# A change to a kernel

A Trainium2 kernel in raw Bass. Each change is traced through the code before it is run; then its result is given, and at the end why.

## The inputs

From the reference program:

~~~python
D_MODEL = 1024
BATCH = 1
SEQ = 512
DEPTH = 2
N_MIXERS = 2
N_A_LAYERS = (DEPTH + 1) // 2
N_B_LAYERS = DEPTH // 2
HEAD_DIM = 64
ATTN_SCALE = HEAD_DIM ** -0.5
A_DILATED = ((128, 1), (512, 4), (2048, 16))
A_N_GROUPS = 3
A_HEADS_PER_GROUP = D_MODEL // HEAD_DIM
A_HEADS = A_N_GROUPS * A_HEADS_PER_GROUP
A_GROUP_WIDTH = A_HEADS_PER_GROUP * HEAD_DIM
A_IN_COLS = A_N_GROUPS * 3 * A_GROUP_WIDTH
B_HEADS = D_MODEL // HEAD_DIM
B_WIDTH = B_HEADS * HEAD_DIM
B_IN_COLS = 3 * B_WIDTH + B_HEADS
Q_BLOCK = 128
REL_BUCKETS = 32
REL_MAX_DIST = 2048
N_GROUPS = 4
EXPERTS_PER_GROUP = 4
N_EXPERTS = N_GROUPS * EXPERTS_PER_GROUP
EXPERT_FF = D_MODEL // 4
TOP_K_IN_GROUP = 2
EPS = 1e-6
NEG_INF = -1e30
DEPTH_2 = 1
SSM_WIDTH = D_MODEL // 2
SSM_GROUP_SIZE = 16
SSM_GROUPS = SSM_WIDTH // SSM_GROUP_SIZE
SSM_STATE = 64
DT_MIN = 1e-3
DT_MAX = 1e-1
POOL_WIDTH = D_MODEL // 2
POOL_WINDOWS = (2, 4, 8, 16)
POOL_GROUPS = len(POOL_WINDOWS)
_drawn_inputs = setup_inputs
def setup_inputs(seed=0):
    out = dict(first_inputs(seed))
    for name, value in second_inputs(seed + 1).items():
        if name != "x":
            out[name + "_2"] = value
    return out
def setup_inputs(seed=0):
    import zlib
    import numpy as np
    out = dict(_drawn_inputs(seed))
    spreads = {}
    factors = {'norm_mix': 8.0,
     'norm_ffn': 4.099,
     'rel_bias': 4.679,
     'a_q_norm': 8.0,
     'a_k_norm': 8.0,
     'b_f_bias': 8.0,
     'b_q_norm': 8.0,
     'b_k_norm': 8.0,
     'router_group_b': 8.0,
     'router_expert_b': 8.0,
     'b_in_2': 40.01,
     'ssm_log_dt_2': 46.904,
     'ssm_lam_re_2': 64.0,
     'ssm_lam_im_2': 44.152,
     'ssm_b_re_2': 62.744,
     'ssm_b_im_2': 64.0,
     'ssm_c_re_2': 62.552,
     'ssm_c_im_2': 63.672,
     'ssm_b_glu_2': 64.0,
     'norm_g_2': 8.0,
     'ssm_d_2': 2.771,
     'ssm_w_glu_2': 7.877,
     'pool_scale_2': 8.0}
    for name, (base, spread) in spreads.items():
        noise = np.random.default_rng([zlib.crc32(name.encode()), seed]).standard_normal(out[name].shape)
        drawn = base * np.exp(spread * noise) if base else spread * noise
        out[name] = __import__('jax').numpy.asarray(drawn.astype(out[name].dtype))
    for name, factor in factors.items():
        out[name] = (out[name] * factor).astype(out[name].dtype)
    return out
~~~

## The kernel

This version passes the check below. Parts that the changes do not touch are left out, as marked.

~~~python
from contextlib import ExitStack
import numpy as np
import concourse.bass as bass
from concourse import mybir
F32 = mybir.dt.float32
F32R = mybir.dt.float32r
ALU = mybir.AluOpType
ACT = mybir.ActivationFunctionType
AX = mybir.AxisListType.X
P = 128
SEQ = 512
D = 1024
KT = D // P
# ... lines 14 to 16 left out
PAIRS = HEADS // 2
GROUPS = 3
DILATION = (1, 4, 16)
N_EXP = 16
EPG = 4
FF = D // 4
EPS = 1e-6
# ... lines 24 to 27 left out
ARENA = 23616
# ... lines 29 to 31 left out
SG = 32
SC = 16
SP_ = 64
ST = SG * SP_ // P
CH = 8
NCH = SEQ // CH
ADA_AFTER = ((1, 1, 0), (2, 1, 1), (2, 1, 1))
POOL_WINDOWS = (2, 4, 8, 16)
COLS = {}
def _columns():
    at = 0
# ... lines 43 to 50 left out
def weight_order():
    order = [("w_ada0", n) for n in range(16)]
# ... lines 53 to 60 left out
    def moe(layer):
        def expert(e):
            return [(f"w_{x}{layer}", 2 * e + n) for n in range(2) for x in ("gate", "up")]
        found = []
        for e in range(N_EXP):
            found += expert(e)
            if e % EPG == 0 and e:
                found += [(f"w_down{layer}", KT * (e // EPG - 1) + n) for n in range(KT)]
        return found + [(f"w_down{layer}", KT * 3 + n) for n in range(KT)]
    order += moe(0)
# ... lines 71 to 78 stand in the diff
    def __init__(self, sem):
        self.sem, self.count, self.steps, self.reached = sem, 0, [], {}
    def wait(self, marks):
        for mark in marks:
            if mark is None:
                continue
            sem, value = mark
            if self.reached.get(sem.name, 0) < value:
                self.reached[sem.name] = value
                self.steps.append((None, (sem, value), {}, None))
    def do(self, instruction, *args, after=(), signal=True, **kw):
        self.wait(after)
        if not signal:
            self.steps.append((instruction, args, kw, None))
            return None
        self.count += 1
        self.steps.append((instruction, args, kw, (self.sem, 1)))
        return (self.sem, self.count)
    def last(self):
        return (self.sem, self.count) if self.count else None
    def play(self, engine):
        for instruction, args, kw, inc in self.steps:
# ... lines 101 to 104 left out
            else:
                instruction(*args, **kw).then_inc(*inc)
class Rotation:
    def __init__(self, tiles):
        self.tiles, self.users, self.n = tiles, [[] for _ in tiles], -1
    def take(self):
        self.n += 1
        i = self.n % len(self.tiles)
        users, self.users[i] = self.users[i], []
        return i, self.tiles[i], users
    def used(self, i, *marks):
        self.users[i] += marks
def build(nc, a, out):
    ctx = ExitStack()
    with ctx:
        def sb(name, shape, dt=F32):
            return ctx.enter_context(nc.sbuf_tensor(name, shape, dt))
        def sem(name):
            return ctx.enter_context(nc.semaphore(name))
        bank = [ctx.enter_context(nc.psum_tensor(f"bank{i}", [P, 512], F32)) for i in range(8)]
        pe, act, dve, pool = (Lane(sem(f"{n}_done")) for n in ("pe", "act", "dve", "pool"))
        sp = Lane(sem("sp_unused"))
        V, S, T, G = nc.vector, nc.scalar, nc.tensor, nc.gpsimd
        dma_count = {}
        def dma(lane, engine, dst, src, s, after=()):
            lane.wait(after)
            dma_count[s.name] = dma_count.get(s.name, 0) + 16
            lane.steps.append((engine.dma_start, (dst, src), {}, (s, 16)))
            return (s, dma_count[s.name])
        def everything():
            return [lane.last() for lane in (pe, act, dve, pool)]
        def phase():
            marks = everything()
            for lane in (pe, act, dve, pool):
                lane.wait(marks)
        mul, add, sub = ALU.mult, ALU.add, ALU.subtract
        x = sb("x", [P, KT, SEQ])
        h_high = sb("h_high", [P, KT, SEQ], F32R)
        h_low = sb("h_low", [P, KT, SEQ], F32R)
# ... lines 144 to 146 left out
        slot_sem = [sem(f"slot{i}_loaded") for i in range(SLOTS)]
# ... lines 148 to 154 left out
        eps = sb("eps", [P, 1])
        gain = sb("gain", [P, 4])
        rs = sb("rs", [P, SEQ])
# ... lines 158 to 161 left out
        edge = sb("edge", [P, 4, 16])
        sq = Rotation([sb(f"sq{i}", [P, SEQ]) for i in range(2)])
        vals = Rotation([sb(f"val{i}", [P, SEQ]) for i in range(2)])
        arena = sb("arena", [P, ARENA])
        arena_at = nc.sbuf_base - 4 * ARENA
# ... lines 167 to 173 left out
        def cut(at, shape):
            n = int(np.prod(shape))
            assert at + n <= ARENA, (at, n)
            names = "abcd"[:len(shape)]
            v = arena[:, at:at + n]
            if len(shape) > 1:
                v = v.rearrange(f"p ({' '.join(names)}) -> p {' '.join(names)}",
                                **{k: s for k, s in zip(names, shape)})
            return v
        def col(name, i=0, n=1):
            return cols[:, COLS[name][0] + i:COLS[name][0] + i + n]
        s_cols, s_const, s_x, s_bias, s_scratch, s_out = (sem(n) for n in (
            "columns_loaded", "constants_loaded", "x_loaded", "bias_rows", "scratch_moved", "out_stored"))
        cols_in = dma(sp, nc.sync, cols[:, :], a["cols"], s_cols)
        for dst, src in ((ident, "ident"), (halves, "halves"), (ones, "ones")):
# ... lines 189 to 191 left out
        order = weight_order()
# ... lines 193 to 229 left out
        def matmuls(steps, after):
            pe.wait(after)
            for n, (o, w, m, start, stop) in enumerate(steps):
                mark = pe.do(T.matmul, o, w, m, start=start, stop=stop, signal=n == len(steps) - 1)
            return mark
        def transposes(steps, after):
            pe.wait(after)
            for n, (o, i) in enumerate(steps):
                mark = pe.do(T.transpose, o, i, ident[:i.shape[0], :i.shape[0]], signal=n == len(steps) - 1)
            return mark
        class Unit:
# ... lines 241 to 249 left out
            def times(self, o, moving, after=(), cols=range(KT), first=True, last=True, final=True):
                pe.wait([self.ready, *after])
                steps = []
                for n, k in enumerate(cols):
                    high, low, mark = moving(n)
                    pe.wait([mark])
# ... lines 256 to 265 left out
        def halve(value, high, low, after, dst_free=(), engine=None):
            m = act.do(S.activation, high, value, ACT.Copy, after=[*after, *dst_free])
            lane, e = engine or (dve, V)
            return lane.do(e.tensor_tensor, low, value, high.bitcast(F32), sub, after=[m, *dst_free])
        eps_set = dve.do(V.memset, eps[:, :], EPS)
# ... lines 271 to 280 left out
        def ada_unit(layer, unit, banks, products=ada_prod, multiplier=(pool, G)):
# ... lines 282 to 315 left out
        def inverse_root(width, summed):
            logged = act.do(S.activation, rs[:, :], bank[2][:, :], ACT.Ln, bias=eps[:, :],
                            scale=1.0 / width, after=[summed, eps_set, *rs_free])
            norm_free[:] = [logged]
            return act.do(S.activation, rs[:, :], rs[:, :], ACT.Exp, scale=-0.5, after=[logged])
        def ln_and_exp():
            act.do(S.preload_act_table_set, "natural_log_exp_and_others", signal=False)
        class Norm:
            def __init__(self):
                self.waiting, self.n = None, 0
            def feed(self, k, mark):
                i, tile, users = sq.take()
                squared = act.do(S.activation, tile[:, :], x[:, k, :], ACT.Square, after=[mark, *users])
                self.sum_up()
                self.waiting = (i, tile, squared)
            def sum_up(self):
                if self.waiting:
                    i, tile, squared = self.waiting
                    self.summed = matmuls([(bank[2][:, :], ones[:, :], tile[:, :], self.n == 0,
                                            self.n == KT - 1)], [squared, const_in, *norm_free])
                    sq.used(i, self.summed)
                    self.n += 1
# ... lines 338 to 346 stand in the diff
                    split_next()
                found = []
# ... lines 349 to 363 left out
        norm_free, rs_free = [], []
# ... lines 365 to 581 left out
                def step(*args, after=()):
                    return dve.do(V.tensor_tensor, *args, after=[dve.last(), *after])
# ... lines 584 to 680 left out
        def project_out(name, x_gate, src, banks, started=()):
# ... lines 682 to 698 left out
        but2 = [bank[i] for i in (0, 1, 3, 4, 5, 6, 7)]
# ... lines 700 to 704 left out
        for dst, src in ((onehot, "onehot"), (masked, "masked"), (rel, "rel_bias")):
# ... lines 706 to 720 left out
        s_table = sem("bias_tile_loaded")
        sums = Norm()
# ... lines 723 to 733 left out
        stored = dma(pool, G, diag_dram, diag, s_bias, [diag_done])
# ... lines 735 to 741 left out
        src, started = attend(0, [(g, f) for f in range(PAIRS) for g in range(GROUPS)], h_in, more_ada)
        attended = everything()
        sums = project_out("w_out0", lambda n: mod[:, 0, 16 + n:17 + n], src, Rotation(but01), started)
# ... lines 745 to 751 stand in the diff
            first = cut(at + 180, [4])
            lg = cut(at + 192, [TB, 20])
            small = {n: cut(at + 272 + 16 * i, [TB, 4]) for i, n in enumerate(
                ("ge", "oh", "es", "oh1", "oh2", "tmp"))}
            one = {n: cut(at + 400 + 4 * i, [TB]) for i, n in enumerate(
                ("gmax", "gsum", "gw", "best", "m1", "m2", "w1", "w2"))}
            quad = cut(at + 448, [TB, 4, 4])
# ... lines 759 to 765 stand in the diff
                router_in = dma(pool, G, dst, src, s_router, attended)
            h_in = modulated(layer, 1, "norm_ffn", sums, [router_in])
# ... lines 768 to 770 left out
            def router_logits():
                pe.wait([rl])
                for k in range(KT):
                    high, low, mark = h_in[k]
                    pe.wait([mark])
# ... lines 776 to 842 left out
            def gated(e, parts):
# ... lines 844 to 849 left out
                for n, (si, st, m) in enumerate(parts):
                    m = dve.do(V.tensor_tensor, st, st, rb[:, :], mul, after=[spread_, m])
                    banks.used(ri, m)
                    high, low = (t[side][:, at + n, :] for t in (hid_high, hid_low))
# ... lines 854 to 856 left out
            def down(q):
                for n in range(KT):
# ... lines 859 to 861 left out
                    m = dve.do(V.scalar_tensor_tensor, x[:, n, :], b[:, :], mod[:, layer, 40 + n:41 + n],
                               x[:, n, :], mul, add, after=[done])
# ... lines 864 to 869 stand in the diff
                first_ = products(e, 0)
                if e == 0:
# ... lines 872 to 877 stand in the diff
                if e == 1:
# ... lines 879 to 886 stand in the diff
            return sums
        sums = moe(0, sums)
        s_f = sem("forget_loaded")
# ... lines 890 to 894 left out
        def forget():
            i, b, users = tr_banks.take()
            pe.wait([f_in, *users])
            for k in range(KT):
                high, low, mark = h_in[k]
                pe.wait([mark])
# ... lines 901 to 940 left out
                    decay_rows(4 + 4 * (c == 0) * (n == 1) + 8 * (c == 1) * (n == 1) + e)
# ... lines 942 to 981 stand in the diff
            c(V.scalar_tensor_tensor, par["r"], par["k"], -c1, par["ang"], mul, add)
# ... lines 983 to 1025 stand in the diff
            c(V.tensor_tensor, ca_re[:, :, n, :], t16a, t16b, sub)
# ... lines 1027 to 1050 stand in the diff
                    s_, rows = g // 2, slice(SP_ * (g % 2), SP_ * (g % 2) + SP_)
                    o = b[0:SC, P * j:P * j + P]
# ... lines 1053 to 1076 stand in the diff
            src = b[:, :]
            if permuted:
                src = src.rearrange("p (c i) -> p i c", i=CH)
                dst = dst.rearrange("p (i c) -> p i c", i=CH)
# ... lines 1081 to 1158 stand in the diff
                    g = 2 * sx + e
                    rows = slice(SP_ * e, SP_ * e + SP_)
                    o = b[:, NCH * s_:NCH * s_ + NCH]
                    steps.append((o, toep[:, g, :], u_chunks[:, g, :], True, False))
                    steps.append((o, ca_re[rows, sx, 1:, :].rearrange("p n c -> p (n c)"),
# ... lines 1164 to 1231 stand in the diff
            for j in range(2):
                i, b, users = banks2.take()
                done = unit.times(b[:, :], lambda k: ya_in[k], users, range(4 * j, 4 * j + 4),
                                  final=j == 1)
                m = act.do(S.activation, ta[:, 2 * u + j, :], b[:, :], ACT.Sigmoid,
# ... lines 1237 to 1254 stand in the diff
            for name, src, gate in (("w_branch_a", ya_in, ga), ("w_branch_b", yb_in, gb)):
                unit = Unit(name, u)
                for j in range(2):
                    n = 2 * u + j
# ... lines 1259 to 1265 stand in the diff
                n = 2 * u + j
                m = pool.do(G.tensor_tensor, ga[:, n, :], ga[:, n, :], gb[:, n, :], add,
                            after=[done_u["w_branch_a", j], done_u["w_branch_b", j]])
                m = halve(ga[:, n, :], merged_high[:, n, :], merged_low[:, n, :], [m])
                merged.append((merged_high[:, n, :], merged_low[:, n, :], m))
        sums = project_out("w_out2", None, lambda k: merged[k], Rotation(but2))
        inverse = sums.scale()
        for k in range(KT):
            m = dve.do(V.scalar_tensor_tensor, x[:, k, :], x[:, k, :], col("final_g", k), rs[:, :],
                       mul, mul, after=[inverse])
            stored = dma(act, S, out[:, k, :], x[:, k, :], s_out, [m])
        act.wait([stored, x_in])
        block = ctx.enter_context(nc.Block())
        @block.sync
        def _(engine):
            sp.play(engine)
        @block.tensor
        def _(engine):
            pe.play(engine)
        @block.scalar
        def _(engine):
# ... lines 1287 to 1346 left out
    edge = np.ones((P, 4, 16), np.float32)
    for n, win in enumerate(POOL_WINDOWS):
# ... lines 1349 to 1351 left out
    for layer in range(2):
# ... lines 1353 to 1384 left out
    for name, shape in (("diag_scratch", [16, 704]), ("tap_scratch", [SC, SG, P]),
                        ("u_scratch", [P, 4, CH, NCH]), ("y_scratch", [P, SG, NCH])):
# ... lines 1387 to 1392 left out
~~~

## The check

Each version is built for the chip and then run in the instruction-level simulator with its race detector on. The run must end, and the outputs must be finite and agree with the reference within bounds. A version can fail by a data race, a semaphore race, a deadlock, NaN or inf, wrong values, a read of memory that it has not written, or a refusal by the build. The simulator fills memory that was never written with NaN and refuses most reads of bytes that still belong to an earlier tile. The race detector takes semaphore waits and drains, with what follows from them, as order. Queue order serves between TensorE's matmuls and transposes, except in the row-tile case below; on another engine it does not order a compute instruction's write after an earlier compute instruction's read, whatever the distance. It also counts as data races, when nothing orders them, two engines on one PSUM bank and 32-partition quadrant, reads included; two matmuls from different row tiles of one tiling mode into one bank and quadrant; and two Pool instructions in which different Q7 cores both read or both write the same 16 partitions, the cores being counted from each operand's start partition. A wait on an engine's compute instruction covers its earlier compute instructions. Most reads of SBUF or PSUM bytes last written under another tensor's name are refused, padding included.

## Change 1, to the kernel above

~~~diff
--- before.py
+++ after.py
@@ -71,8 +71,9 @@
     order += [("w_in1", c * PAIRS + f) for f in range(PAIRS) for c in range(3)]
     order += [("w_out1", n) for n in range(KT)]
     order += moe(1)
-    order += [("w_in2", n) for n in range(32)]
+    order += [("w_in2", n) for n in (*range(8), *range(12, 16), *range(8, 12), *range(16, 26))]
     order += [("w_glu", n) for n in range(2)]
+    order += [("w_in2", n) for n in range(26, 32)]
     order += [(name, n) for n in range(4) for name in ("w_branch_a", "w_branch_b")]
     return order + [("w_out2", n) for n in range(KT)]
 class Lane:
@@ -338,9 +339,11 @@
                     self.waiting = None
             def scale(self):
                 self.sum_up()
-                ln_and_exp()
                 assert self.n == KT
-                return inverse_root(D, self.summed)
+                rooted = act.do(S.activation, rs[:, :], bank[2][:, :], ACT.Sqrt, bias=eps[:, :],
+                                scale=1.0 / D, after=[self.summed, eps_set, *rs_free])
+                norm_free[:] = [rooted]
+                return dve.do(V.reciprocal, rs[:, :], rs[:, :], after=[rooted])
             def apply(self, weight, shift, after, h_free=()):
                 inverse = self.scale()
                 while split_n[1] - sum(x is not None for x in splits[:used_n[0]]) < 2:
@@ -745,7 +748,7 @@
         w_router_high = sb("w_router_high", [P, KT, 20], F32R)
         w_router_low = sb("w_router_low", [P, KT, 20], F32R)
         moe_done = []
-        def moe(layer, sums, beside=()):
+        def moe(layer, sums, beside=lambda turn_, banks: None):
             at = 0
             router_w = cut(at, [KT, 20])
             router_b = cut(at + 160, [20])
@@ -759,7 +762,7 @@
             gates = cut(at + 512, [TB, N_EXP])
             gate_t = cut(at + 576, [SEQ])[0:16, :]
             router_rows = cut(at + 1088, [SEQ])[0:20, :]
-            silu = Rotation([cut(at + 1600 + 512 * i, [SEQ]) for i in range(6)])
+            silu = Rotation([cut(at + 1600 + 512 * i, [SEQ]) for i in range(5)])
             s_router = sem(f"router{layer}_loaded")
             for dst, src in ((router_w, a[f"w_router{layer}"]), (router_b, a[f"b_router{layer}"]),
                              (first, a["first"])):
@@ -864,6 +867,7 @@
                     banks.used(i, m)
                     if q == 3:
                         sums.feed(n, m)
+                        beside(2 * N_EXP + n, banks)
                 hid_free[q % 2] = [done]
             parts = {}
             for e in range(N_EXP):
@@ -872,6 +876,7 @@
                     logits_in = router_logits()
                 if e > 1:
                     gated(e - 1, parts.pop(e - 1))
+                beside(2 * e, banks)
                 parts[e] = [first_, products(e, 1)]
                 if e == 0:
                     gates_ready[0] = route(logits_in)
@@ -879,8 +884,7 @@
                     gated(0, parts.pop(0))
                 if e % EPG == 0 and e:
                     down(e // EPG - 1)
-                for work in beside:
-                    work(e)
+                beside(2 * e + 1, banks)
             gated(N_EXP - 1, parts.pop(N_EXP - 1))
             down(3)
             moe_done[:] = everything()
@@ -942,40 +946,50 @@
         src, started = attend(1, [(0, f) for f in range(PAIRS)], h_in, more_decay)
         attended = everything()
         sums = project_out("w_out1", lambda n: mod[:, 1, 16 + n:17 + n], src, Rotation(but01), started)
-        sums = moe(1, sums)
-        phase()
-        at = [0]
-        def take(*shape):
-            v = cut(at[0], list(shape))
-            at[0] += int(np.prod(shape))
-            return v
-        ua, za, ub, zb = (take(4, SEQ) for _ in range(4))
-        ga, gb = cut(8192, [8, SEQ]), cut(12288, [8, SEQ])
-        ca_re, ca_im = take(ST, 9, SC), take(ST, 9, SC)
-        toep = take(SG, P)
-        bt = toep.rearrange("p (r s) n -> p r s n", r=2)
-        bt_re, bt_im = bt[:, 0], bt[:, 1]
-        par = {n: take(ST) for n in ("dt", "mag", "ang", "k", "r", "cos", "sin", "are", "aim", "den",
-                                     "nre", "t1", "t2", "cre", "cim", "half_pi", "mag8")}
-        pw_re, pw_im = take(9, ST), take(9, ST)
-        work = at[0]
-        s_ssm = sem("ssm_loaded")
-        bre_t, bim_t, cre_t, cim_t = (take(ST, SC) for _ in range(4))
-        for dst, src in ((bre_t, "b_re"), (bim_t, "b_im"), (cre_t, "c_re"), (cim_t, "c_im")):
-            ssm_in = dma(pool, G, dst, a[src], s_ssm)
+        def placed(at, *shapes):
+            found = []
+            for shape in shapes:
+                found.append(cut(at, list(shape)))
+                at += int(np.prod(shape))
+            return found
+        names = ("dt", "mag", "ang", "k", "r", "cos", "sin", "are", "aim", "den", "nre", "t1", "t2", "cre",
+                 "cim", "mag8")
+        par = dict(zip(names, placed(4160, *[(ST,)] * len(names))))
+        pw_re, pw_im = placed(4432, (9, ST), (9, ST))
+        bb_re, bb_im, cre_t, cim_t, bre_t, bim_t = placed(4720, *[(ST, SC)] * 6)
+        ba_re, ba_im = placed(6720, *[(ST, CH, SC)] * 2)
+        ca_re, ca_im = placed(10816, *[(ST, 9, SC)] * 2)
+        t16a, t16b = placed(1088, *[(ST, SC)] * 2)
+        taps = cut(0, [SG, P])[0:16, :]
+        s_ssm, s_taps = sem("ssm_loaded"), sem("taps_moved")
+        tap_dram = a["tap_scratch"]
+        lre, lim = col("lam_re", 0, ST), col("lam_im", 0, ST)
         def c(fn, *args, after=(), **kw):
             return dve.do(fn, *args, after=[dve.last(), *after], **kw)
-        m = act.do(S.activation, par["dt"], col("log_dt", 0, ST), ACT.Exp)
-        c(V.tensor_tensor, par["mag"], par["dt"], col("lam_re", 0, ST), mul, after=[m])
-        m = c(V.tensor_tensor, par["ang"], par["dt"], col("lam_im", 0, ST), mul)
-        mag_done = act.do(S.activation, par["mag"], par["mag"], ACT.Exp, after=[m])
+        def cmul(out_re, out_im, xre, xim, yre, yim, t1, t2):
+            c(V.tensor_tensor, t1, xre, yre, mul)
+            c(V.tensor_tensor, t2, xim, yim, mul)
+            c(V.tensor_tensor, out_re, t1, t2, sub)
+            c(V.tensor_tensor, t1, xre, yim, mul)
+            c(V.tensor_tensor, t2, xim, yre, mul)
+            return c(V.tensor_tensor, out_im, t1, t2, add)
+        def over_c(v):
+            return v.unsqueeze(2).broadcast_to([P, ST, SC])
+        ssm = {}
+        def load_parameters():
+            for dst, src in ((bre_t, "b_re"), (bim_t, "b_im"), (cre_t, "c_re"), (cim_t, "c_im")):
+                ssm["in"] = dma(pool, G, dst, a[src], s_ssm, attended)
+            m = act.do(S.activation, par["dt"], col("log_dt", 0, ST), ACT.Exp, after=attended)
+            c(V.tensor_tensor, par["mag"], par["dt"], col("lam_re", 0, ST), mul, after=[m])
+            m = c(V.tensor_tensor, par["ang"], par["dt"], col("lam_im", 0, ST), mul)
+            ssm["mag"] = act.do(S.activation, par["mag"], par["mag"], ACT.Exp, after=[m])
         MAGIC = 1.5 * 2.0 ** 23
         two_pi = 2 * np.pi
         c1 = float(np.float32(6.28125))
         c2 = float(np.float32(np.floor((two_pi - c1) * 2 ** 22) / 2 ** 22))
         c3 = float(two_pi - c1 - c2)
         PI = float(np.nextafter(np.float32(np.pi), np.float32(0)))
-        for name, turn_, shift in (("sin", 0.0, 0.0), ("cos", 0.25, np.pi / 2)):
+        def reduced_angle(turn_, shift):
             c(V.tensor_scalar, par["k"], par["ang"], float(1 / two_pi), turn_, mul, add)
             c(V.tensor_scalar, par["k"], par["k"], MAGIC, None, add)
             c(V.tensor_scalar, par["k"], par["k"], -MAGIC, None, add)
@@ -983,43 +997,44 @@
             c(V.scalar_tensor_tensor, par["r"], par["k"], -c2, par["r"], mul, add)
             c(V.scalar_tensor_tensor, par["r"], par["k"], -c3, par["r"], mul, add)
             c(V.tensor_scalar, par["r"], par["r"], float(shift), PI, add, ALU.min)
-            m = c(V.tensor_scalar, par["r"], par["r"], -PI, None, ALU.max)
-            m = act.do(S.activation, par[name], par["r"], ACT.Sin, after=[m])
-            dve.wait([m])
-        c(V.tensor_tensor, par["are"], par["mag"], par["cos"], mul, after=[mag_done])
-        c(V.tensor_tensor, par["aim"], par["mag"], par["sin"], mul)
-        lre, lim = col("lam_re", 0, ST), col("lam_im", 0, ST)
-        c(V.tensor_tensor, par["t1"], lre, lre, mul)
-        c(V.tensor_tensor, par["t2"], lim, lim, mul)
-        c(V.tensor_tensor, par["den"], par["t1"], par["t2"], add)
-        c(V.reciprocal, par["den"], par["den"])
-        c(V.tensor_scalar, par["nre"], par["are"], -1.0, None, add)
-        for name, x1, y1, x2, y2, op in (("cre", "nre", lre, "aim", lim, add),
-                                         ("cim", "aim", lre, "nre", lim, sub)):
-            c(V.tensor_tensor, par["t1"], par[x1], y1, mul)
-            c(V.tensor_tensor, par["t2"], par[x2], y2, mul)
-            c(V.tensor_tensor, par["t1"], par["t1"], par["t2"], op)
-            c(V.tensor_tensor, par[name], par["t1"], par["den"], mul)
-        def cmul(out_re, out_im, xre, xim, yre, yim, t1, t2, lane=c, after=()):
-            lane(V.tensor_tensor, t1, xre, yre, mul, after=after)
-            lane(V.tensor_tensor, t2, xim, yim, mul)
-            lane(V.tensor_tensor, out_re, t1, t2, sub)
-            lane(V.tensor_tensor, t1, xre, yim, mul)
-            lane(V.tensor_tensor, t2, xim, yre, mul)
-            return lane(V.tensor_tensor, out_im, t1, t2, add)
-        c(V.memset, pw_re[:, 0, :], 1.0)
-        c(V.memset, pw_im[:, 0, :], 0.0)
-        for n in range(1, CH + 1):
+            return c(V.tensor_scalar, par["r"], par["r"], -PI, None, ALU.max)
+        def sine():
+            m = reduced_angle(0.0, 0.0)
+            ssm["sin"] = act.do(S.activation, par["sin"], par["r"], ACT.Sin, after=[m])
+        def cosine():
+            dve.wait([ssm["sin"]])
+            m = reduced_angle(0.25, np.pi / 2)
+            ssm["cos"] = act.do(S.activation, par["cos"], par["r"], ACT.Sin, after=[m])
+        def transition():
+            c(V.tensor_tensor, par["are"], par["mag"], par["cos"], mul, after=[ssm["mag"], ssm["cos"]])
+            c(V.tensor_tensor, par["aim"], par["mag"], par["sin"], mul)
+            c(V.tensor_tensor, par["t1"], lre, lre, mul)
+            c(V.tensor_tensor, par["t2"], lim, lim, mul)
+            c(V.tensor_tensor, par["den"], par["t1"], par["t2"], add)
+            c(V.reciprocal, par["den"], par["den"])
+            c(V.tensor_scalar, par["nre"], par["are"], -1.0, None, add)
+        def input_factor():
+            for name, x1, y1, x2, y2, op in (("cre", "nre", lre, "aim", lim, add),
+                                             ("cim", "aim", lre, "nre", lim, sub)):
+                c(V.tensor_tensor, par["t1"], par[x1], y1, mul)
+                c(V.tensor_tensor, par["t2"], par[x2], y2, mul)
+                c(V.tensor_tensor, par["t1"], par["t1"], par["t2"], op)
+                c(V.tensor_tensor, par[name], par["t1"], par["den"], mul)
+            c(V.memset, pw_re[:, 0, :], 1.0)
+            c(V.memset, pw_im[:, 0, :], 0.0)
+        def power(n):
             cmul(pw_re[:, n, :], pw_im[:, n, :], pw_re[:, n - 1, :], pw_im[:, n - 1, :],
                  par["are"], par["aim"], par["t1"], par["t2"])
-        bb_re, bb_im = take(ST, SC), take(ST, SC)
-        ba_re, ba_im = take(ST, CH, SC), take(ST, CH, SC)
-        t16a, t16b = cut(0, [ST, SC]), cut(256, [ST, SC])
-        def over_c(v):
-            return v.unsqueeze(2).broadcast_to([P, ST, SC])
-        cmul(bb_re, bb_im, over_c(par["cre"]), over_c(par["cim"]), bre_t, bim_t, t16a, t16b,
-             after=[ssm_in])
-        for n in range(CH + 1):
+        def input_weights():
+            dve.wait([ssm["in"]])
+            cmul(bb_re, bb_im, over_c(par["cre"]), over_c(par["cim"]), bre_t, bim_t, t16a, t16b)
+        squared = [(par["cos"], par["sin"])]
+        def square(n):
+            dst = (par["are"], par["aim"]) if n % 2 == 0 else (par["cre"], par["cim"])
+            cmul(*dst, *squared[-1], *squared[-1], par["t1"], par["t2"])
+            squared.append(dst)
+            c(V.tensor_tensor, par["mag8"], *([par["mag8" if n else "mag"]] * 2), mul)
+        def output_weights(n):
             pr, pi = over_c(pw_re[:, n, :]), over_c(pw_im[:, n, :])
             c(V.tensor_tensor, t16a, pr, cre_t, mul)
             c(V.tensor_tensor, t16b, pi, cim_t, mul)
@@ -1027,24 +1042,13 @@
             c(V.tensor_tensor, t16a, pr, cim_t, mul)
             c(V.tensor_tensor, t16b, pi, cre_t, mul)
             c(V.tensor_tensor, t16a, t16a, t16b, add)
-            ca_done = c(V.tensor_scalar, ca_im[:, :, n, :], t16a, -1.0, None, mul)
-            if n < CH:
-                ba_done = cmul(ba_re[:, :, CH - 1 - n, :], ba_im[:, :, CH - 1 - n, :], pr, pi,
-                               bb_re, bb_im, t16a, t16b)
-        r = Rotation(but2)
-        for src, dst in ((ba_re, bt_re), (ba_im, bt_im)):
-            for q in range(0, ST, 4):
-                i, b, users = r.take()
-                done = transposes([(b[:, P * j:P * j + P],
-                                    src[:, q + j, :, :].rearrange("p n c -> p (n c)"))
-                                   for j in range(4)], [ba_done, *users])
-                m = act.do(S.activation, dst[:, q:q + 4, :].rearrange("p s n -> p (s n)"), b[:, :],
-                           ACT.Copy, after=[done])
-                r.used(i, m)
-        taps = cut(2048, [SG, P])[0:16, :]
-        for q in range(SG // 4):
+            ssm["ca"] = c(V.tensor_scalar, ca_im[:, :, n, :], t16a, -1.0, None, mul)
+        def delayed_inputs(n):
+            ssm["ba"] = cmul(ba_re[:, :, CH - 1 - n, :], ba_im[:, :, CH - 1 - n, :],
+                             over_c(pw_re[:, n, :]), over_c(pw_im[:, n, :]), bb_re, bb_im, t16a, t16b)
+        def tap_rows(q, banks):
             for par_ in range(2):
-                i, b, users = r.take()
+                i, b, users = banks.take()
                 steps = []
                 for j in range(2):
                     g = 4 * q + 2 * j + par_
@@ -1053,24 +1057,55 @@
                     for n, (bb, ca) in enumerate(((bb_re, ca_re), (bb_im, ca_im))):
                         steps.append((o, bb[rows, s_, :], ca[rows, s_, 0:CH, :].rearrange("p n c -> p (n c)"),
                                       n == 0, n == 1))
-                done = matmuls(steps, [ca_done, *users])
+                done = matmuls(steps, [ssm["ca"], *users])
                 taps_in = act.do(S.activation, taps[:, 4 * q + par_:4 * q + par_ + 3:2, :],
                                  b[0:SC, 0:256].rearrange("p (j n) -> p j n", j=2), ACT.Copy,
-                                 after=[done, ca_done, ba_done])
-                r.used(i, taps_in)
-        s_taps = sem("taps_moved")
-        tap_dram = a["tap_scratch"]
-        stored = dma(pool, G, tap_dram, taps, s_taps, [taps_in])
-        phase()
-        pool.wait([stored])
-        act.wait([stored])
-        dve.wait([stored])
-        taps_stored = stored
-        at[0] = work
-        w_re, w_im, s_re, s_im = (take(ST, NCH) for _ in range(4))
-        u_chunks = take(SG, NCH)
-        rot_im, rot_re, tw1, tw2 = (cut(4096 + 1024 * i, [ST, NCH]) for i in range(4))
+                                 after=[done, ssm["ba"], ssm["experts"]])
+                banks.used(i, taps_in)
+            if q == SG // 4 - 1:
+                ssm["taps"] = dma(pool, G, tap_dram, taps, s_taps, [taps_in])
+        first_steps = [load_parameters, sine, cosine, transition, input_factor,
+                       *[lambda n=n: power(n) for n in range(1, CH + 1)], input_weights,
+                       *[lambda n=n: square(n) for n in range(3)]]
+        last_steps = [step for n in range(CH + 1) for step in
+                      ((lambda n=n: output_weights(n)), (lambda n=n: delayed_inputs(n)))][:-1]
+        def ssm_beside(turn_, banks):
+            if turn_ < 25:
+                if turn_ >= 4 and first_steps:
+                    first_steps.pop(0)()
+                return
+            if turn_ < 32:
+                assert not first_steps
+                for step in last_steps[:3]:
+                    step()
+                del last_steps[:3]
+                return
+            assert not last_steps
+            if turn_ == 32:
+                ssm["experts"] = pool.last()
+            tap_rows(turn_ - 32, banks)
+        sums = moe(1, sums, ssm_beside)
+        ua, za = placed(0, *[(4, SEQ)] * 2)
+        ub = cut(4432, [4, SEQ])
+        rot_re, rot_im, tw1, tw2 = placed(4432, *[(ST, NCH)] * 4)
+        win_a, win_b = placed(6480, (SEQ,), (SEQ,))
+        u_chunks = cut(8528, [SG, NCH])
+        ya = cut(8528, [4, SEQ])
+        ga, gb = placed(10816, (8, SEQ), (8, SEQ))
+        toep = cut(15424, [SG, P])
+        bt = toep.rearrange("p (r s) n -> p r s n", r=2)
+        bt_re, bt_im = bt[:, 0], bt[:, 1]
+        pool_w = cut(19008, [4, P])
+        w_re, w_im, s_re, s_im = placed(19520, *[(ST, NCH)] * 4)
+        y_sb = cut(19520, [SG, NCH])
+        ta, tc_ = placed(19520, *[(4, SEQ)] * 2)
+        tb_ = cut(4432, [4, SEQ])
+        ya_high, ya_low = (nc.alloc_sbuf_tensor_at(f"ya_{name}", [P, 4, SEQ], F32R, offset=arena_at + 4 * at)
+                           for name, at in (("high", 0), ("low", 6480)))
+        s_u, s_y, s_pool = sem("u_moved"), sem("y_moved"), sem("pool_loaded")
         h_in = sums.apply(lambda k: col("norm_g", k), None, [])
+        banks2 = Rotation([bank[i] for i in (0, 1, 3, 4)])
+        taps_stored = ssm["taps"]
         def project_in(n, dst, func, permuted=False, after=()):
             i, b, users = banks2.take()
             done = linear("w_in2", n, lambda k: h_in[k], b[:, :], users)
@@ -1081,78 +1116,94 @@
             m = act.do(S.activation, dst, src, func, bias=col("b_in", n), after=[done, *after])
             banks2.used(i, m)
             return m
-        banks2 = Rotation([bank[i] for i in (0, 1, 3, 4)])
-        ua_in = [project_in(n, ua[:, n, :], ACT.Identity, True) for n in range(4)]
-        s_u = sem("u_moved")
+        r = Rotation([bank[i] for i in (5, 6, 7)])
+        ua_in = []
+        for n in range(4):
+            ua_in.append(project_in(n, ua[:, n, :], ACT.Identity, True, [taps_stored]))
+            src, dst = ((ba_re, bt_re), (ba_im, bt_im))[n // 2]
+            for q in (8 * (n % 2), 8 * (n % 2) + 4):
+                i, b, users = r.take()
+                turned = transposes([(b[:, P * j:P * j + P],
+                                      src[:, q + j, :, :].rearrange("p n c -> p (n c)"))
+                                     for j in range(4)], [ssm["ba"], *users])
+                m = act.do(S.activation, dst[:, q:q + 4, :].rearrange("p s n -> p (s n)"), b[:, :],
+                           ACT.Copy, after=[turned])
+                r.used(i, m)
+        bt_in = m
         u_dram = a["u_scratch"]
         stored = dma(pool, G, u_dram, ua.rearrange("p t (i c) -> p t i c", i=CH), s_u, ua_in)
         view = u_dram.rearrange("(e c) t i n -> i c t e n", c=SC)
         for i in range(CH):
             for t in range(4):
                 u_in = dma(pool, G, u_chunks[SC * i:SC * i + SC, 8 * t:8 * t + 8, :], view[i][:, t], s_u,
-                           [stored])
-        t1, t2 = par["t1"], par["t2"]
-        srcs = (par["cos"], par["sin"])
-        for n in range(3):
-            dst = (par["are"], par["aim"]) if n % 2 == 0 else (par["cre"], par["cim"])
-            cmul(dst[0], dst[1], srcs[0], srcs[1], srcs[0], srcs[1], t1, t2)
-            srcs = dst
-        c(V.tensor_tensor, par["mag8"], par["mag"], par["mag"], mul)
-        c(V.tensor_tensor, par["mag8"], par["mag8"], par["mag8"], mul)
-        c(V.tensor_tensor, par["mag8"], par["mag8"], par["mag8"], mul)
-        c(V.memset, rot_re[:, :, 0], 1.0)
+                           [stored, turned])
+        c(V.memset, rot_re[:, :, 0], 1.0, after=[turned])
         c(V.memset, rot_im[:, :, 0], 0.0)
-        n = 1
-        step_ = srcs
+        n, step_ = 1, squared[-1]
         alt = [(par["cre"], par["cim"]), (par["nre"], par["den"])]
+        za_in = []
         while n < NCH:
             bc = [v.unsqueeze(2).broadcast_to([P, ST, n]) for v in step_]
             cmul(rot_re[:, :, n:2 * n], rot_im[:, :, n:2 * n], rot_re[:, :, 0:n], rot_im[:, :, 0:n],
                  bc[0], bc[1], tw1[:, :, 0:n], tw2[:, :, 0:n])
             nxt = alt[0] if step_[0] is not alt[0][0] else alt[1]
-            cmul(nxt[0], nxt[1], step_[0], step_[1], step_[0], step_[1], t1, t2)
+            cmul(nxt[0], nxt[1], step_[0], step_[1], step_[0], step_[1], par["t1"], par["t2"])
             step_ = nxt
             n *= 2
-        za_in = [project_in(4 + n, za[:, n, :], ACT.Identity, True) for n in range(4)]
-        for dst, turned, bks in ((w_re, bt_re, (0, 1, 3, 4)), (w_im, bt_im, (5, 6, 7, 2))):
+            if len(za_in) < 4:
+                t = len(za_in)
+                za_in.append(project_in(4 + t, za[:, t, :], ACT.Identity, True, [taps_stored]))
+        r = Rotation([bank[i] for i in (5, 6, 7, 2)])
+        r.users = [[bt_in, *norm_free] for _ in r.users]
+        for dst, turned_b in ((w_re, bt_re), (w_im, bt_im)):
             for q in range(4):
-                b = bank[bks[q]]
-                steps = [(b[:, P * s_:P * s_ + P], turned[:, 4 * q + s_, :],
+                bi, b, users = r.take()
+                steps = [(b[:, P * s_:P * s_ + P], turned_b[:, 4 * q + s_, :],
                           u_chunks[:, 8 * q + 2 * s_:8 * q + 2 * s_ + 2, :], True, True) for s_ in range(4)]
-                done = matmuls(steps, [u_in, *everything()[1:3]])
+                done = matmuls(steps, [u_in, bt_in, *users])
                 for e in range(2):
                     rows_ = slice(SP_ * e, SP_ * e + SP_)
                     w_done = act.do(S.activation, dst[rows_, 4 * q:4 * q + 4, :],
                                     b[rows_, :].rearrange("p (s e n) -> p s e n", s=4, e=2)[:, :, e, :],
                                     ACT.Copy, after=[done])
-        banks2.users = [[w_done] for _ in banks2.users]
+                r.used(bi, w_done)
         norm_free[:] = [w_done]
         toep_clear = pool.do(G.memset, toep, 0.0, after=[done])
         for i in range(CH):
             toep_in = dma(pool, G, toep[SC * i:SC * i + SC, :, SC * i:P],
                           tap_dram[:, :, 0:P - SC * i], s_taps, [taps_stored, toep_clear])
+        pool_in = dma(pool, G, edge[:, :, :], a["edge"], s_pool)
+        zb, zb_users, zb_in = [], [], []
+        for rotation in (sq, sq, vals, vals):
+            i, tile, users = rotation.take()
+            zb.append(tile[:, :])
+            zb_users.append((rotation, i, users))
+        def gate_in(t):
+            zb_in.append(project_in(12 + t, zb[t], ACT.Identity, after=zb_users[t][2]))
         c(V.tensor_tensor, tw1, w_re, rot_re, mul, after=[w_done])
         c(V.tensor_tensor, tw2, w_im, rot_im, mul)
         c(V.tensor_tensor, s_re, tw1, tw2, add)
         c(V.tensor_tensor, tw1, w_im, rot_re, mul)
         c(V.tensor_tensor, tw2, w_re, rot_im, mul)
         turned_back = c(V.tensor_tensor, s_im, tw1, tw2, sub)
+        gate_in(0)
         for s_ in range(ST):
             for dst, src in ((w_re, s_re), (w_im, s_im)):
                 scanned = dve.do(V.tensor_tensor_scan, dst[:, s_, :],
                                  par["mag8"][:, s_:s_ + 1].broadcast_to([P, NCH]), src[:, s_, :], 0.0,
                                  mul, add, after=[turned_back])
+            if s_ == ST // 2:
+                gate_in(1)
+        gate_in(2)
         c(V.memset, s_re[:, :, 0], 0.0)
         c(V.memset, s_im[:, :, 0], 0.0)
         L = NCH - 1
         s_done = cmul(s_re[:, :, 1:], s_im[:, :, 1:], w_re[:, :, 0:L], w_im[:, :, 0:L],
                       rot_re[:, :, 0:L], rot_im[:, :, 0:L], tw1[:, :, 0:L], tw2[:, :, 0:L])
-        ub_in = [project_in(8 + n, ub[:, n, :], ACT.Identity, after=[s_done]) for n in range(4)]
-        zb_in = [project_in(12 + n, zb[:, n, :], ACT.Identity) for n in range(4)]
-        y_sb = cut(work, [SG, NCH])
+        gate_in(3)
         for half in range(2):
             for e in range(2):
-                b = (bank[5], bank[6], bank[7], bank[2])[2 * half + e]
+                bi, b, users = r.take()
                 steps = []
                 for s_ in range(8):
                     sx = 8 * half + s_
@@ -1164,68 +1215,56 @@
                                   s_re[rows, sx, :], False, False))
                     steps.append((o, ca_im[rows, sx, 1:, :].rearrange("p n c -> p (n c)"),
                                   s_im[rows, sx, :], False, True))
-                done = matmuls(steps, [s_done, toep_in, u_in, act.last(), dve.last()])
+                done = matmuls(steps, [s_done, toep_in, u_in, *users])
                 y_out = act.do(S.activation, y_sb[:, 16 * half + e:16 * half + 16:2, :],
                                b[:, :].rearrange("p (s n) -> p s n", s=8), ACT.Copy, after=[done])
-        s_y = sem("y_moved")
+                r.used(bi, y_out)
+        norm_free[:] = [y_out]
         y_dram = a["y_scratch"]
         stored = dma(pool, G, y_dram, y_sb, s_y, [y_out])
-        ya = cut(work + 4096, [4, SEQ])
         yv = y_dram.rearrange("(i c) (t e) n -> t e c i n", c=SC, e=8)
         for t in range(4):
             for e in range(8):
                 y_in = dma(pool, G, ya[SC * e:SC * e + SC, t, :].rearrange("p (i n) -> p i n", i=CH),
-                           yv[t, e], s_y, [stored, s_done])
-        for n in range(8):
-            ga_in = project_in(16 + n, ga[:, n, :], ACT.Sigmoid)
-        ta, tb_, tc_ = (cut(n, [4, SEQ]) for n in (work, 4096, work + 2048))
-        sums_a, sums_b = (cut(12288 + 2048 * n, [4, SEQ]) for n in range(2))
-        pool_w = cut(16384, [4, P])
-        pooled = []
-        s_cnt = sem("pool_loaded")
-        dma(pool, G, edge[:, :, :], a["edge"], s_cnt)
-        pool_in = dma(pool, G, pool_w, a["pool_w"], s_cnt, [done])
-        for gi, win in enumerate(POOL_WINDOWS):
-            cur, span, flip = ub[:, gi, :], 1, 0
+                           yv[t, e], s_y, [stored])
+        pool_in = dma(pool, G, pool_w, a["pool_w"], s_pool, [done])
+        ub_in = [project_in(8 + n, ub[:, n, :], ACT.Identity, after=[s_done]) for n in range(4)]
+        def window_means(gi):
+            win, cur, span, flip = POOL_WINDOWS[gi], ub[:, gi, :], 1, 0
             while span < win:
-                dst = (sums_a if flip == 0 else sums_b)[:, gi, :]
-                m1 = c(V.tensor_tensor, dst[:, span:], cur[:, span:], cur[:, 0:SEQ - span], add,
-                       after=[*ub_in, y_out])
+                dst = (win_a, win_b)[flip]
+                c(V.tensor_tensor, dst[:, span:], cur[:, span:], cur[:, 0:SEQ - span], add,
+                  after=[ub_in[gi], y_out])
                 c(V.tensor_copy, dst[:, 0:span], cur[:, 0:span])
                 cur, span, flip = dst, 2 * span, 1 - flip
-            m = c(V.tensor_tensor, cur[:, 0:16], cur[:, 0:16], edge[:, gi, :], mul, after=[pool_in])
-            pooled.append(c(V.scalar_tensor_tensor, tc_[:, gi, :], cur, 1.0 / win, ub[:, gi, :], mul, sub))
-        for n in range(8):
-            gb_in = project_in(24 + n, gb[:, n, :], ACT.Sigmoid, after=[pooled[-1]])
-        phase()
-        dve.wait([y_in])
-        act.wait([y_in])
-        all_ = lambda v: v.rearrange("p t n -> p (t n)")
-        for t in range(4):
-            c(V.scalar_tensor_tensor, ya[:, t, :], ua[:, t, :], col("ssm_d", t), ya[:, t, :], mul, add)
+            c(V.tensor_tensor, cur[:, 0:16], cur[:, 0:16], edge[:, gi, :], mul, after=[pool_in])
+            return c(V.scalar_tensor_tensor, tc_[:, gi, :], cur, 1.0 / win, ub[:, gi, :], mul, sub)
+        pooled = []
+        for n in range(4):
+            ga_in = project_in(16 + n, ga[:, n, :], ACT.Sigmoid)
+            pooled.append(window_means(n))
+        def gelu(t):
+            c(V.scalar_tensor_tensor, ya[:, t, :], ua[:, t, :], col("ssm_d", t), ya[:, t, :], mul, add,
+              after=[y_in])
             c(V.tensor_tensor, ta[:, t, :], ya[:, t, :], ya[:, t, :], mul)
             c(V.tensor_tensor, ta[:, t, :], ta[:, t, :], ya[:, t, :], mul)
             m = c(V.scalar_tensor_tensor, ta[:, t, :], ta[:, t, :], 0.044715, ya[:, t, :], mul, add)
-            m = act.do(S.activation, ta[:, t, :], ta[:, t, :], ACT.Tanh,
-                       scale=float(np.sqrt(2 / np.pi)), after=[m])
+            return act.do(S.activation, ta[:, t, :], ta[:, t, :], ACT.Tanh,
+                          scale=float(np.sqrt(2 / np.pi)), after=[m])
+        def gelu_end(t, m):
             c(V.tensor_scalar, ta[:, t, :], ta[:, t, :], 1.0, 0.5, add, mul, after=[m])
-            gelu_done = c(V.tensor_tensor, ya[:, t, :], ta[:, t, :], ya[:, t, :], mul)
-        banks2 = Rotation(bank)
-        def silu_times(dst, zsrc, t, after, **kw):
-            m = act.do(S.activation, tb_[:, t, :], zsrc[:, t, :], ACT.Sigmoid, after=after)
-            c(V.tensor_tensor, tb_[:, t, :], tb_[:, t, :], zsrc[:, t, :], mul, after=[m])
-            return c(V.tensor_tensor, dst[:, t, :], dst[:, t, :], tb_[:, t, :], mul)
-        for gi in range(4):
-            i, b, users = banks2.take()
-            done = matmuls([(b[:, :], pool_w[:, gi, :], tc_[:, gi, :], True, True)],
-                           [*pooled, pool_in, *users])
-            m = act.do(S.activation, tc_[:, gi, :], b[:, :], ACT.Copy, scale=col("pool_scale", gi),
-                       after=[done])
-            banks2.used(i, m)
-            dve.wait([m])
-            yb_ready = silu_times(tc_, zb, gi, [])
-        ya_in = [(h_high[:, t, :], h_low[:, t, :],
-                  halve(ya[:, t, :], h_high[:, t, :], h_low[:, t, :], [gelu_done])) for t in range(4)]
+            m = c(V.tensor_tensor, ya[:, t, :], ta[:, t, :], ya[:, t, :], mul)
+            return (ya_high[:, t, :], ya_low[:, t, :],
+                    halve(ya[:, t, :], ya_high[:, t, :], ya_low[:, t, :], [m, pooled[-1]]))
+        ya_in, tanh_done = [], None
+        for n in range(4):
+            ga_in = project_in(20 + n, ga[:, 4 + n, :], ACT.Sigmoid)
+            if n:
+                ya_in.append(gelu_end(n - 1, tanh_done))
+            tanh_done = gelu(n)
+        gb_in = project_in(24, gb[:, 0, :], ACT.Sigmoid)
+        ya_in.append(gelu_end(3, tanh_done))
+        gb_in = project_in(25, gb[:, 1, :], ACT.Sigmoid)
         glu = []
         for u in range(2):
             unit = Unit("w_glu", u)
@@ -1237,18 +1276,41 @@
                            bias=col("b_glu", 2 * u + j), after=[done])
                 banks2.used(i, m)
                 glu.append(m)
-        for t in range(4):
-            m = act.do(S.activation, tb_[:, t, :], za[:, t, :], ACT.Sigmoid, after=[yb_ready])
+        glu_read = done
+        def mixed_pool(gi):
+            i, b, users = banks2.take()
+            done = matmuls([(b[:, :], pool_w[:, gi, :], tc_[:, gi, :], True, True)],
+                           [pooled[gi], pool_in, *users])
+            m = act.do(S.activation, tc_[:, gi, :], b[:, :], ACT.Copy, scale=col("pool_scale", gi),
+                       after=[done])
+            banks2.used(i, m)
+            m2 = act.do(S.activation, tb_[:, gi, :], zb[gi], ACT.Sigmoid, after=[pooled[-1], zb_in[gi]])
+            c(V.tensor_tensor, tb_[:, gi, :], tb_[:, gi, :], zb[gi], mul, after=[m, m2])
+            m = c(V.tensor_tensor, tc_[:, gi, :], tc_[:, gi, :], tb_[:, gi, :], mul)
+            rotation, i, _ = zb_users[gi]
+            rotation.used(i, m)
+            return m
+        def gated_y(t):
+            m = act.do(S.activation, tb_[:, t, :], za[:, t, :], ACT.Sigmoid, after=[yb_ready[t]])
             c(V.tensor_tensor, tb_[:, t, :], tb_[:, t, :], za[:, t, :], mul, after=[m])
             c(V.tensor_tensor, tb_[:, t, :], tb_[:, t, :], ta[:, t, :], mul, after=glu)
-            ya_ready = c(V.tensor_tensor, ua[:, t, :].rearrange("p (n i) -> p i n", i=CH),
-                         ya[:, t, :].rearrange("p (i n) -> p i n", i=CH),
-                         tb_[:, t, :].rearrange("p (i n) -> p i n", i=CH), mul)
+            return c(V.tensor_tensor, ua[:, t, :].rearrange("p (n i) -> p i n", i=CH),
+                     ya[:, t, :].rearrange("p (i n) -> p i n", i=CH),
+                     tb_[:, t, :].rearrange("p (i n) -> p i n", i=CH), mul, after=[glu_read])
+        yb_ready, ya_ready = [], []
+        for n in range(2, 8):
+            gb_in = project_in(24 + n, gb[:, n, :], ACT.Sigmoid)
+            if n < 6:
+                yb_ready.append(mixed_pool(n - 2))
+            if n > 3:
+                ya_ready.append(gated_y(n - 4))
+        projected = pe.last()
         ya_in = [(h_high[:, t, :], h_low[:, t, :],
-                  halve(ua[:, t, :], h_high[:, t, :], h_low[:, t, :], [ya_ready, *glu])) for t in range(4)]
+                  halve(ua[:, t, :], h_high[:, t, :], h_low[:, t, :], [ya_ready[t], projected]))
+                 for t in range(4)]
         yb_in = [(h_high[:, 4 + t, :], h_low[:, 4 + t, :],
-                  halve(tc_[:, t, :], h_high[:, 4 + t, :], h_low[:, 4 + t, :], [yb_ready])) for t in range(4)]
-        phase()
+                  halve(tc_[:, t, :], h_high[:, 4 + t, :], h_low[:, 4 + t, :], [yb_ready[t], projected]))
+                 for t in range(4)]
         merged = []
         for u in range(4):
             done_u = {}
@@ -1259,7 +1321,8 @@
                     i, b, users = banks2.take()
                     done = unit.times(b[:, :], lambda k: src[k], users, range(4 * j, 4 * j + 4),
                                       final=j == 1)
-                    m = dve.do(V.tensor_tensor, gate[:, n, :], gate[:, n, :], b[:, :], mul, after=[done])
+                    m = dve.do(V.tensor_tensor, gate[:, n, :], gate[:, n, :], b[:, :], mul,
+                               after=[done, gb_in])
                     banks2.used(i, m)
                     done_u[name, j] = m
             for j in range(2):
~~~

### Trace

1. Hunks in order.
 - `weight_order`: `w_in2` becomes 0–7, 12–15, 8–11, 16–25; then `w_glu`, 26–31.
 - `Norm.scale`: Sqrt on ACT, then reciprocal on DVE, in `rs`; `ln_and_exp()` dropped.
 - `moe`: `beside(turn_, banks)`; `silu` 6 tiles → 5; calls at turns 2e, 2e+1, 32+n.
 - SSM parameters: run beside `moe(1)` at arena 4160–15423, `t16a/t16b` 1088–1599, `taps` 0–4095; `phase()` removed.
 - Projections: transposes on banks 5,6,7; rotations; `s_u`, `s_taps`, `s_pool`, `s_y`; `zb` in `sq`/`vals` tiles.
 - Tail: `ya_high/ya_low` over arena words 0 and 6480, four-bank `banks2`, phases removed.

2. Weight order. Calls: `ua` 0–3, `za` 4–7 in the while loop (n=1,2,4,8 of six trips), `gate_in` 12–15, `ub` 8–11, `ga` 16–19 and 20–23, `gb` 24 and 25, glu 0,1, `gb` 26–31, branches. This is the new list exactly.

3. Scale. ACT writes `rs` after `self.summed, eps_set, *rs_free`; the reciprocal waits `rooted`; bank 2 is released by `norm_free[:] = [rooted]`. Consumers get the DVE mark. 1/sqrt(mean+eps) is the former value. ScalarE Sqrt is inside its budget by the Trainium skill's "ScalarE: Activation LUTs", which also says a compiler pass puts a table load before each activation that needs one. Closes.

4. Five silu tiles: can a slot be retaken before its reader is recorded? Taking one tile per `products`: 0a,0b,1a,1b hold slots 0–3, then `gated(0)` records its readers; 2a takes slot 4, `gated(1)`, 2b takes slot 0, already recorded. At most four are live. Closes.

5. Turns. `first_steps` has 5+8+1+3=17 items, popped at turns 4–20. `last_steps` has 17 items, three per turn at 25–31 (21 places). Turns 32–39 run `tap_rows(0..7)`, SG//4=8. Both asserts hold. `square` gives mag·mag, then two squarings: mag^8; `cre` is overwritten at turn 19, after `input_weights` at 17.

6. Space beside the MoE: silu ends at 1600+2560=4160. `par` 4160–4415, `pw` 4432–4719, six tensors 4720–6255, `ba` 6720–10815, `ca` 10816–15423. Where the hidden tiles lie is left out. Does `ba` hit a half still read? The first write above 6256 is at turn 25 (e=12), after `down(2)` was traced; its DVE updates wait on `done` of those matmuls, and `c` is on DVE, so even if side 0 were there its PE reads are complete. Side 1, if it lay below 15424, would be hit; no printed line places it there.

7. `load_parameters` DMA waits `attended` only. At turn 4 Pool already stands behind expert marks if `halve` uses it; `project_out`'s source placement is left out. ACT itself has waited for the norm sum, behind every projection matmul.

8. `t16` on `router_rows`: first used at turn 17; routing finished at e=0, and the expert gates used on DVE derive from it. Closes.

9. `taps` overwrite silu, `gate_t` and `t16`. `taps_in` waits `done` (behind `ssm["ca"]`, the last `t16` reader), `ssm["ba"]`, and `ssm["experts"] = pool.last()`. The last named covers silu reads only if the low halving in `gated` is on Pool; that line is left out. The DVE multiply by `rb` precedes the halving and consumed the `gate_t` spread. Meanwhile `down(3)`'s own matmuls in front of `tap_rows(0)` on PE must wait for all hidden tiles of expert 15, low halves included; PE's `done` therefore gives ACT that order as well. Closes without the unseen line.

10. Tap matmuls: `g % 2 == par_`, so one row tile per bank; the next use waits `taps_in`. Two start groups use disjoint columns, each complete before the next, harmless under the bit-clearing rule of the Trainium skill's "PSUM — Partial Sum Buffer". The store follows the last `taps_in`.

11. No phase before `h_in = sums.apply`. Fresh `banks2` and `r`: who covers the last bank readers? ACT's Sqrt is behind `taps_in` of turn 39 and behind the sum over all x updates, which DVE made after reading its banks. PE waits the h marks before the first projection, and transposes follow it. h overwrites are behind the norm sum, later on PE than every expert product. Closes.

12. `ua` 0–2047 and `za` 2048–4095 wait `taps_stored`. `s_taps`: 16, then eight loads to 144, issued only after Pool waited 16. `s_u`: 16, then 32 loads, waited in full. `s_pool`: only 32 is waited. `s_y`: the 32 loads wait the store. No wait can be met by a different set.

13. `ba` → `bt`: n=0,1 give q 0,4,8,12 of the real part, n=2,3 the imaginary. `rot_re` (4432) and `u_chunks` (8528–10575) are written over `pw`, `bb`, `ba` only after `turned`, the last PE transpose, itself later than tap matmuls. Closes.

14. `r` on 5,6,7,2: seeded with `bt_in` and the Sqrt mark. Eight w takes, four y takes, each preceded by the recorded ACT read. `toep_clear` waits the last w matmul. y matmuls wait `s_done`, `toep_in`, `u_in`. `norm_free = [y_out]` covers bank 2 for the final norm.

15. `y_sb` 19520–21567 over `w_re/w_im`: ACT writes after PE, behind `s_done`. `ya` loads over `u_chunks` wait `stored`, behind every y matmul. `ga` 10816–14911 and `gb` 14912–19007 lie on `ca` and `toep`; ACT has already waited the last y matmul. `pool_w` 19008–19519 waits `done`. `tc_` 21568–23615 over `s_re/s_im` waits `y_out`. The end is 23616 = ARENA.

16. `ub` 4432–6479 over `rot` waits `s_done`. `win_a/win_b` over `tw1` are chained on DVE. `tb_` over `ub` waits `pooled[-1]`.

17. `zb` tiles: two of `sq`, two of `vals`; writes carry their users. No printed line takes either rotation before `mixed_pool` releases them with the DVE mark, which is behind the ACT sigmoid.

18. `ya_high` at word 0 is `ua`. Tile t is written after `gelu_end(t)`'s DVE work, later than `gelu(t)` read `ua[:, t]`; `gelu(t+1)` reads the next 512 words, not yet overwritten. `ya_low` 6480–8527 waits `pooled[-1]`. Later `gated_y` writes all of `ua[:, t]` under the arena name after `glu_read`, then `halve` reads it: names match. `ta[:, t]` is overwritten by the glu sigmoid after PE, which waited all four halvings.

19. Final halvings into `h_high/h_low` wait `projected`, taken after `project_in(31)`. Merge multiplies wait `gb_in`, later on ACT than `ga_in`. `merged_high`'s address is left out; its writes follow Pool, DVE and branch matmuls, which consumed `ua` and `tc_`. Words 10816–19007 are still live as `ga/gb`; no printed line places it there.

20. Cycles: every wait names a mark made earlier in the trace, so none closes a loop. The riskiest new access is the `ba`/`ca` writes at turn 25 over possible hidden tiles, closed by `down(2)`'s DVE `after=[done]`; next is `ya_high` over `ua`, closed by the per-tile order. Only the unseen tensor addresses remain open. The forecast is a pass.

Verdict before the run: it passes the check (chance of passing: 79 in 100).

### Result

The version failed with a data race.

~~~text
PsumBankConflict: PSUM bank conflict (core 0): PE WRITE(bank0) and the earlier DVE READ(bank0) both use PSUM bank 0, partitions 0-31, and nothing orders them: the earlier instruction is DVE instruction #2373 and engine PE is only synchronized with DVE instructions through #2372.
Prior Instruction I-19779 : DVE TensorTensor wait:S[pe_done]>=1180 out=[dt.float32@arena_set+13888:[[23616, 128], [1, 512]]] in=[dt.float32@arena_set+13888:[[23616, 128], [1, 512]], dt.float32@bank0_set:[[512, 128], [1, 512]]] op=AluOpType.mult  update:S[dve_done]++1
Current Instruction I-12325 :  PE Matmult wait:S[dve_done]>=2116 out=[dt.float32@bank0_set:[[512, 128], [1, 512]]] in=[dt.float32r@merged_high_53_set:[[4096, 128], [1, 512]], dt.float32r@w_low_set+1024:[[3072, 128], [1, 128]]] start_tensor_calc=True stop_tensor_calc=False tile_size=(128, 128) tile_position=(0, 0) 
~~~

## Trying a fix

The earlier instruction is DVE #2373: output at arena word 13888 = 10816 + 6 * 512, so `ga[:, 6, :]`, the multiply of `w_branch_a` for u=3, j=0. It reads bank 0. The PE matmul reads `merged_high` and starts the first `w_out2` sum in bank 0; PE is synchronized only through #2372. The change's four-bank `banks2` puts the four products of u=3 on banks 0, 1, 3, 4, while `Rotation(but2)` begins again at bank 0 with empty user lists. The former `Rotation(bank)` put u=3 on banks 4 to 7. The `merged[0]` mark precedes all u=3 reads, so it orders none of them. A repair must give PE the recorded readers of all four banks. Waiting before `project_out` does so without relying on its left-out lines. The fresh `banks2` and `r` follow waits already found sufficient in step 11.

~~~diff
--- before.py
+++ after.py
@@ -1332,4 +1332,5 @@
                 m = halve(ga[:, n, :], merged_high[:, n, :], merged_low[:, n, :], [m])
                 merged.append((merged_high[:, n, :], merged_low[:, n, :], m))
+        pe.wait([mark for users in banks2.users for mark in users])
         sums = project_out("w_out2", None, lambda k: merged[k], Rotation(but2))
         inverse = sums.scale()
~~~

The lists hold the four DVE multiplies of u=3, one for each bank, so every `w_out2` write follows the last branch read of banks 0, 1, 3 and 4. Banks 5, 6, 7 and 2 were last read by ACT for `y_sb`, and later ACT marks already reach PE. The marks precede the wait in the trace and depend on no `w_out2` matmul, so no cycle arises. No space is added. The remaining risk is a second fault in the final projection or norm, hidden until now. Chance of passing: 88 in 100.

The patched version passed the check.

The run confirms that the PE wait on the recorded readers closes the reported race and that no other fault follows under this check; the patched version was not run on a chip. It cures the fault. It gives up a little overlap: the first `w_out2` matmul, which writes only bank 0, now also waits for the readers of banks 1, 3 and 4. The words "must give PE the recorded readers of all four banks" ask for more than the fault does. Only bank 0 is reported, and the mark of `merged[6]` is a DVE halving behind all four multiplies of u=3, so the other banks are covered if the first sum takes all its k before a second bank is written; the lines of `project_out` that decide this are left out. No other printed place needs mending.

## Why change 1 failed

Order between engines on one PSUM bank and quadrant has to come from marks; a `Rotation` supplies them only for readers recorded in its own list. The rule is in the check's text and in the Trainium skill's PSUM page.

Before the change, `Rotation(bank)` served 8 takes and then 16, so bank 0 was last read at u=2 and the four reads of u=3 lay on other banks. The takes of u=3 did not wait for that u=2 read either, since they reused the banks of u=1; what ordered it, likely the weights' `self.ready` mark, stands in lines left out.

A chip could be harmed: overlap raises `PSUM_COLLISION` with wrong data, and an early write replaces an unread product (not run).

The trace in hindsight. No step visited `Rotation(but2)` at `w_out2`. Step 11 asked of the fresh `banks2` and `r` who covers the last bank readers, but the same question was never put to the fresh `Rotation(but2)`, whose line the diff leaves unchanged. Step 19 followed only the SBUF data of the merge ("its writes follow Pool, DVE and branch matmuls"), and step 20 declared only tensor addresses open, which was false: the order on bank 0 was open too. In effect the data marks of `merged` were left to protect the banks.

The printed code was enough to raise the question: `pe.wait([mark])` in `Unit.times` takes one k at a time, so the data mark of k=0 is only a u=0 mark. Whether `self.ready` or `project_out` brings a later one is in lines left out; the message shows that nothing orders the read of bank 0. After the change `banks2` serves 32 projections, 4 GLU products and 4 pool products before the branches; 40 takes on four banks leave no remainder, so each u starts at bank 0. The patched version leaves the two rotations of step 11 unseeded and passes, which agrees with that step.

To carry over. When a change shrinks or replaces a PSUM rotation, count its takes to the end and check, for each bank of the next fresh rotation, that the waits PE has made by its first write there cover the bank's last reader, even if that rotation's line is unchanged. The first bank has the fewest such waits in front of it.
